# A change to a kernel

A Trainium2 kernel in raw Bass. Each change is traced through the code before it is run; then its result is given, and at the end why.

## The inputs

From the reference program:

~~~python
D_MODEL = 1024
BATCH = 1
SEQ = 512
DEPTH = 1
MLSTM_HEADS = 4
MLSTM_HEAD_DIM = D_MODEL // 8
MLSTM_WIDTH = MLSTM_HEADS * MLSTM_HEAD_DIM
HGRN_HEADS = 4
HGRN_HEAD_DIM = D_MODEL // 8
HGRN_WIDTH = HGRN_HEADS * HGRN_HEAD_DIM
MIX_WIDTH = MLSTM_WIDTH + HGRN_WIDTH
CONV_WIDTH = 4
MLSTM_CHUNK = 64
HGRN_CHUNK = 16
D_FF = ((8 * D_MODEL // 3 + 255) // 256) * 256
FFN_RESIDUAL_WEIGHT = 0.5
EPS = 1e-6
N_MOD = 9
M_NEG = -1e30
PROJ_SPLITS = [MLSTM_WIDTH, MLSTM_WIDTH, MLSTM_WIDTH, MLSTM_WIDTH, 2 * MLSTM_HEADS,
               HGRN_WIDTH, HGRN_WIDTH, HGRN_WIDTH, HGRN_WIDTH]
PROJ_WIDTH = sum(PROJ_SPLITS)
PROJ_IDX = list(np.cumsum(PROJ_SPLITS)[:-1])
DEPTH_2 = 2
N_MIXERS = 2
D_FF_2 = 4 * D_MODEL
NORM_EPS = 1e-6
GLA_HEADS = 4
GLA_DK = D_MODEL // 2 // GLA_HEADS
GLA_DV = D_MODEL // GLA_HEADS
GLA_GATE_RANK = 16
GLA_TAU = 16.0
GLA_CHUNK = 64
GLA_IN = 2 * GLA_HEADS * GLA_DK + 2 * D_MODEL + GLA_GATE_RANK
DIFF_HEADS = 8
DIFF_DV = 2 * DIFF_DH
Q_BLOCK = 128
def setup_inputs(seed=0):
    out = dict(first_inputs(seed))
    for name, value in second_inputs(seed + 1).items():
        if name != "x":
            out[name + "_2"] = value
    return out
def setup_inputs(seed=0):
    import zlib
    import numpy as np
    out = dict(_drawn_inputs(seed))
    spreads = {}
    factors = {'ffn1_pre_g': 4.922,
     'ffn1_post_g': 6.568,
     'mix_pre_g': 2.886,
     'mix_post_g': 3.35,
     'mlstm_conv_b': 64.0,
     'mlstm_norm_g': 20.392,
     'hgrn_lb_logits': 2.69,
     'hgrn_norm_g': 4.793,
     'ffn2_pre_g': 5.425,
     'ffn2_post_g': 7.495,
     'gla_b_a_2': 4.99,
     'gla_b_r_2': 8.0,
     'gla_norm_g_2': 5.782,
     'diff_lambda_2': 2.817,
     'diff_subln_g_2': 6.263}
    for name, (base, spread) in spreads.items():
        noise = np.random.default_rng([zlib.crc32(name.encode()), seed]).standard_normal(out[name].shape)
        drawn = base * np.exp(spread * noise) if base else spread * noise
        out[name] = __import__('jax').numpy.asarray(drawn.astype(out[name].dtype))
    for name, factor in factors.items():
        out[name] = (out[name] * factor).astype(out[name].dtype)
    return out
~~~

## The kernel

This version passes the check below. Parts that the changes do not touch are left out, as marked.

~~~python
import math
from collections import deque
from contextlib import ExitStack
import numpy as np
import concourse.bass as bass
from concourse import mybir
S = 512
D = 1024
NT = D // 128
EPS = 1e-6
NRAW = 6
NW = 4
NTMP = 8
FFN_GROUPS = (8, 6, 8)
ADA_PLAN = [((2, 4, 3, 5, 7, 6, 8), None, "ffn1_up2"), ((10, 9, 11, 13, 12), "ffn2_up0", "ffn2_up2"),
            ((14, 16, 15, 17, 19, 18), "mlp0_up0", "mlp0_up3"), ((20,), "mlp1_up0", "mlp1_up1")]
BIG = 1e30
# ... lines 18 to 24 stand in the diff
    ("mix_pre_g", 8), ("mix_post_g", 8), ("mlstm_conv_w", 32), ("mlstm_conv_b", 8),
    ("mlstm_norm_g", 4), ("hgrn_lb_logits", 8), ("hgrn_norm_g", 4), ("ffn2_pre_g", 8),
# ... lines 27 to 33 stand in the diff
QK_ORDER = (0, 4, 1, 5, 2, 6, 3, 7)
LEVELS = [1, 2, 4, 8, 16, 32, 64]
ALL_LEVELS = LEVELS + [128, 256]
# ... lines 37 to 39 left out
    at, out = 0, {}
# ... lines 41 to 44 left out
def constants():
    c = np.zeros((128, NCONST), np.float32)
    i = np.arange(128)
    c[:, IDENT:IDENT + 128] = np.eye(128)
    c[:, ONES:ONES + 128] = 1.0
    for g in (0, 64):
        for d in range(8):
            c[g + d + 8, PERM + g + d] = -1.0
            c[g + d, PERM + g + d + 8] = 1.0
            c[g + d, INVF_C] = c[g + d + 8, INVF_C] = INV_FREQ[d]
    c[:, CAUS:CAUS + 128] = np.where(i[None, :] < i[:, None], BIG, 0.0)
# ... lines 56 to 61 stand in the diff
    m[:, 7, :] = (i[:, None] // 64 == i[None, :] // 64) & (i[:, None] <= i[None, :])
    for n, h in enumerate(LEVELS):
        s, t = i[:, None], i[None, :]
        m[:, n, :] = (s // (2 * h) == t // (2 * h)) & (s % (2 * h) < h) & (t % (2 * h) >= h)
    return c, m.reshape(128, 1024).astype(np.uint8)
class Signals:
    def __init__(self, make):
        self.make, self.sem, self.count, self.at, self.emptied = make, {}, {}, {}, {}
# ... lines 70 to 72 left out
    def up(self, kind, *key, bank=None):
        if kind not in self.sem:
            self.sem[kind] = self.make("s_" + kind)
        n = self.count[kind] = self.count.get(kind, 0) + 1
        if self.rehearsal:
            assert (kind, key) not in self.at, (kind, key)
            self.at[kind, key] = n
            if bank is not None:
                self.emptied[bank] = (kind, key)
        assert self.at[kind, key] == n, (kind, key)
        return self.sem[kind], 1
    def on(self, kind, *key):
        if self.rehearsal:
            return None, 1
        return self.sem[kind], self.at[kind, key]
class Banks:
# ... lines 89 to 92 left out
        self.turn, self.before = deque(range(len(self.tiles))), {}
# ... lines 94 to 97 left out
        before, self.before[b], self.of[key] = self.before.get(b), key, b
        return self.tiles[b], before
    def let_go(self, key):
        self.turn.append(self.of[key])
    def at(self, *key):
        return self.tiles[self.of.get(key, 0)]
# ... lines 104 to 109 left out
    def wait_ge(self, sem, value):
        if sem is None:
            return
        if self.seen.get(sem.name, 0) < value:
            self.seen[sem.name] = value
            self.engine.wait_ge(sem, value)
class Rehearsal:
    def matmul(self, *operands, **settings):
        return self
# ... lines 119 to 130 left out
def plan(k, dram):
    lin, ada, marks = [], {}, {}
# ... lines 133 to 136 left out
    def add(name, tag, width=1024):
# ... lines 138 to 167 left out
    ada[3] = [x for n in range(4) for x in ada.pop(n, [])]
# ... lines 169 to 180 left out
        self.k, self.e, self.w, self.sig, self.u, self.ahead = k, e, Once(e), k.sig, 0, deque()
# ... lines 182 to 185 left out
class Pe(Engine):
    def bank(self, *key, hold=False):
        tile, before = self.k.banks.take(key, hold)
        if before is not None and not self.sig.rehearsal:
            self.w.wait_ge(*self.sig.on(self.sig.emptied[before][0], *self.sig.emptied[before][1]))
        return tile
    def linear(self, tag, x, order=range(8), kts=None):
        w, sig, e, k = self.w, self.sig, self.e, self.k
        xh, xl, lo, st = x
# ... lines 195 to 198 left out
        for kt in order:
# ... lines 200 to 202 left out
    def three(self, out, u, kt, xh, xl, first, last):
# ... lines 204 to 208 left out
        mm = e.matmul(out, wl, xh, start=False, stop=last)
        if last:
            mm.then_inc(*self.sig.up("lin", u))
    def pair(self, tags, x, hi, order=range(8), hook_at=None, hook=None):
        w, sig, e, k = self.w, self.sig, self.e, self.k
        xh, xl, lo, st = x
        us = [self.count(tag) for tag in tags]
        outs = [self.bank("u", u) for u in us]
        order = list(order)
        for kt in order:
            if kt == hook_at:
                hook()
            w.wait_ge(*sig.on(hi, *st, kt))
            for u, out in zip(us, outs):
                w.wait_ge(*sig.on("wlo", u))
                c = slice(128 * kt, 128 * kt + 128)
                e.matmul(out, k.whi[:, u % NW, c], xh[:, kt, :], start=kt == order[0], stop=False)
                e.matmul(out, k.wlo[:, u % NW, c], xh[:, kt, :], start=False, stop=False)
        for u, out in zip(us, outs):
            for kt in order:
                w.wait_ge(*sig.on(lo, *st, kt))
                mm = e.matmul(out, k.whi[:, u % NW, 128 * kt:128 * kt + 128], xl[:, kt, :], start=False,
                              stop=kt == order[-1])
            mm.then_inc(*sig.up("lin", u))
    def tokens(self, tag, x):
        w, sig, e, k = self.w, self.sig, self.e, self.k
        xh, xl, lo, st = x
        outs = [self.bank("t", self.u, j) for j in range(4)]
        for kp in range(4):
            u = self.count(tag)
            w.wait_ge(*sig.on("wlo", u))
            for j in range(4):
                for k2 in range(2):
                    kt = 2 * kp + k2
                    w.wait_ge(*sig.on(lo, *st, kt))
                    c, t = slice(512 * k2, 512 * k2 + 512), slice(128 * j, 128 * j + 128)
                    wh, wl = k.whi[:, u % NW, c], k.wlo[:, u % NW, c]
                    e.matmul(outs[j], xh[:, kt, t], wh, start=kt == 0, stop=False)
                    e.matmul(outs[j], xl[:, kt, t], wh, start=False, stop=False)
                    mm = e.matmul(outs[j], xh[:, kt, t], wl, start=False, stop=kt == 7)
# ... lines 249 to 255 stand in the diff
        outs = [self.bank("u", u) for u in us]
        def high(kt, group):
            w.wait_ge(*sig.on(hi, *st, kt))
            c = slice(128 * kt, 128 * kt + 128)
            for u in group:
                w.wait_ge(*sig.on("wlo", u))
                out = outs[u - us[0]]
                e.matmul(out, k.whi[:, u % NW, c], xh[:, kt, :], start=kt == 0, stop=False)
                e.matmul(out, k.wlo[:, u % NW, c], xh[:, kt, :], start=False, stop=False)
        def low(kt, u):
            w.wait_ge(*sig.on(lo, *st, kt))
            mm = e.matmul(outs[u - us[0]], k.whi[:, u % NW, 128 * kt:128 * kt + 128], xl[:, kt, :], start=False,
                          stop=kt == NT - 1)
            if kt == NT - 1:
                mm.then_inc(*sig.up("lin", u))
        for n in range(NT + lag):
# ... lines 272 to 293 stand in the diff
        self.w.wait_ge(self.k.s_cst, 16)
        if before is not None and not self.sig.rehearsal:
            self.w.wait_ge(*self.sig.on(self.sig.emptied[before][0], *self.sig.emptied[before][1]))
        for _ in range(n):
            self.e.matmul(out, self.k.ones, self.k.cst[:, 0:S], start=True, stop=True)
    def column(self, out, col, sq, first, last):
        for j in range(4):
            mm = self.e.matmul(out[:, col + j:col + j + 1], sq[:, 128 * j:128 * j + 128], self.k.one,
                               start=first and j == 0, stop=last and j == 3)
        return mm
# ... lines 304 to 315 left out
        w, sig, k = self.w, self.sig, self.k
# ... lines 317 to 332 left out
    def spread(self, key, cols, col):
        e, k = self.e, self.k
        out = self.bank(*key)
        for j in range(4):
            mm = e.matmul(out[:, 128 * j:128 * j + 128], cols[:, col + j:col + j + 1].to_broadcast([128, 128]), k.ident,
                          start=True, stop=True)
        mm.then_inc(*self.sig.up("spread", *key))
    def root(self, st, warm=2):
# ... lines 341 to 346 left out
    def ffn(self, st, counts, gated):
        k = self.k
        y = (k.yhi, k.ylo, "ylo", (st,))
        def up(g):
            tag, n = f"{st}_up{g}", counts[g] * (2 if gated else 1)
# ... lines 352 to 361 stand in the diff
            a = (k.ahi[st][g % 2], k.alo[st][g % 2], "alo", (st, g))
            for n in range(NT):
                self.linear(f"{st}_dn{g}", a, kts=counts[g])
# ... lines 365 to 367 left out
            down(g - 1)
        down(len(counts) - 1)
        if gated:
# ... lines 371 to 379 stand in the diff
            out = self.bank("sc", st, h, n)
            for j in range(4):
                c = slice(128 * j, 128 * j + 128)
                mm = e.matmul(out[:, c], kk[:, h, c], q[:, h, c], start=True, stop=True)
            mm.then_inc(*sig.up("score", st, h, n))
# ... lines 385 to 389 left out
        for n, hh in enumerate(k.levels[st]):
            for h in range(4):
# ... lines 392 to 398 left out
                if hh == 128:
                    e.matmul(out[:, 0:128], kk[:, h, 0:128], q[:, h, 128:256], start=True, stop=True)
                    mm = e.matmul(out[:, 128:256], kk[:, h, 256:384], q[:, h, 384:512], start=True, stop=True)
                else:
                    e.matmul(out[:, 0:256], kk[:, h, 0:128], q[:, h, 256:512], start=True, stop=True)
                    mm = e.matmul(out[:, 256:512], kk[:, h, 128:256], q[:, h, 256:512], start=True, stop=True)
                mm.then_inc(*sig.up("score", st, h, n))
            bg()
    def mix_values(self, st, i, h, vals, col):
        w, sig, e, k = self.w, self.sig, self.e, self.k
# ... lines 409 to 412 left out
        at = 0
        for j in range(4):
            v = vals[:, j, col:col + 128]
            mm = e.matmul(out[:, 128 * j:128 * j + 128], v, attd[:, h, j, :], start=j == 0, stop=j == 3)
# ... lines 417 to 420 left out
        mm.then_inc(*sig.up("mixv", st, i))
    def mix(self):
        w, sig, e, k = self.w, self.sig, self.e, self.k
# ... lines 424 to 431 left out
        def bg():
# ... lines 433 to 438 left out
            elif i == 9:
# ... lines 440 to 444 left out
                for j in range(4):
                    mm = e.matmul(out[:, 16 + 4 * j:20 + 4 * j], bsum[0:4, 128 * j:128 * j + 128],
                                  k.cst[0:4, IDENT:IDENT + 4], start=True, stop=True)
                mm.then_inc(*sig.up("gsel", "col"))
# ... lines 449 to 475 left out
        def outputs(h):
            X = k.Xs[h % 2]
# ... lines 478 to 484 left out
            for j in range(4):
                for i in range(j, 4):
                    a, r = STARTS[j] + 128 * (i - j), 4 * h + i
                    mm = e.matmul(den[:, r:r + 1], X[:, a:a + 128], k.one, start=i == j == 0, stop=j == 3)
# ... lines 489 to 537 left out
        w, sig, e, k = self.w, self.sig, self.e, self.k
# ... lines 539 to 582 left out
    def diff(self):
        w, sig, e, k = self.w, self.sig, self.e, self.k
# ... lines 585 to 599 left out
        def turn(n):
            h, kind = divmod(n, 3)
            if kind == 2:
                out = self.bank("vt", h)
                w.wait_ge(*sig.on("vcopy", h))
                for j in range(4):
                    c = slice(128 * j, 128 * j + 128)
                    mm = e.transpose(out[:, c], k.tm(7)[:, c], k.ident)
# ... lines 608 to 614 left out
        for n, kt in k.d_before[0:4]:
# ... lines 616 to 618 left out
        for n, kt in k.d_before[4:8]:
# ... lines 620 to 622 left out
        for n, kt in k.d_before[8:]:
            part(n, kt)
        def softmaxes(s, h, i):
# ... lines 626 to 629 left out
            for c in range(2):
                rows = slice(64 * c, 64 * c + 64)
                e.matmul(outs[c][:, 0:wd], k.dq[rows, h, 128 * i:128 * i + 128], k.dk[rows, h, 0:wd],
                         start=True, stop=True).then_inc(*sig.up("dscore", s, c))
        def turned(s, h, i):
            out = self.bank("dt", s)
            w.wait_ge(*sig.on("dcomb", s))
            for j in range(i + 1):
                c = slice(128 * j, 128 * j + 128)
                mm = e.transpose(out[:, c], k.dp[:, s % 3, 0, c], k.ident)
            mm.then_inc(*sig.up("dturn", s))
        def values(s, h, i):
# ... lines 642 to 644 left out
            for j in range(i + 1):
                mm = e.matmul(out[:, 128 * i:128 * i + 128], k.dvals[:, j, 128 * h:128 * h + 128],
                              k.daT[:, s % 2, 128 * j:128 * j + 128], start=j == 0, stop=j == i)
            mm.then_inc(*sig.up("dval", s))
# ... lines 649 to 681 left out
        for n, kt in k.d_parts[34]:
            part(n, kt)
        norm_columns(7)
        for n, kt in k.d_parts[35]:
# ... lines 686 to 695 left out
    def program(self):
        k = self.k
        self.w.wait_ge(k.s_cst, 16)
# ... lines 699 to 706 stand in the diff
        self.gla()
        self.root("gla")
        self.ffn("mlp0", [8] * 4, False)
# ... lines 710 to 714 left out
class Act(Engine):
# ... lines 716 to 718 left out
    def prep_to(self, u):
        k, w = self.k, self.w
        while self.ready <= min(u, len(k.lin) - 1):
            n = self.ready
            width = k.lin[n][3]
            slot, times = k.slot("lin", n)
            w.wait_ge(k.s_raw[slot], 16 * times)
            if n >= NW:
                w.wait_ge(*self.sig.on("lin", n - NW))
            self.e.activation(k.whi[:, n % NW, 0:width], k.raw[:, slot, 0:width],
                              k.ACT.Copy).then_inc(*self.sig.up("whi", n))
            self.ready += 1
    def unit(self, tag):
        u = self.ahead.popleft() if self.ahead else self.count(tag)
        self.prep_to(u + NW - 1)
        return u
    def four(self, tags):
        self.ahead.extend([self.count(tag) for tag in tags])
        self.prep_to(self.ahead[0] + NW)
    def pair(self, tags, hook=None):
        us = [self.count(tag) for tag in tags]
# ... lines 740 to 744 left out
    def tokens(self, tag, kind, first, dst):
        us = [self.count(tag) for _ in range(4)]
        self.prep_to(us[0] + NW + 1)
        for j in range(4):
            self.w.wait_ge(*(self.sig.on("tok", us[0], j) if j < 3 else self.sig.on("lin", us[3])))
            self.e.activation(dst(j), self.k.banks.at("t", us[0], j), self.k.ACT.Copy).then_inc(
                *self.sig.up(kind, first[0], first[1] + j, bank=("t", us[0], j)))
        self.prep_to(us[0] + NW + 2)
    def ready_root(self):
        self.w.wait_ge(self.k.s_cst, 16)
        self.e.activation(self.k.stat[:, 16:17], self.k.eps, self.k.ACT.Sqrt)
    def square(self, kind, key, dst, src):
        self.e.activation(dst, src, self.k.ACT.Square).then_inc(*self.sig.up(kind, *key))
# ... lines 758 to 763 left out
    def bridge_square(self, st, n, z):
        k, w, sig = self.k, self.w, self.sig
# ... lines 766 to 771 left out
        w.wait_ge(*sig.on("coef", st + "z"))
        self.e.activation(k.tm(6 if n == 0 else 7)[:, 0:S], z, k.ACT.Square, scale=k.coef[:, 8 + n:9 + n]).then_inc(
# ... lines 774 to 784 left out
    def prenorm(self, st, sums, v_shift):
        k, w, sig = self.k, self.w, self.sig
        self.prep_to(self.u + NW - 1)
# ... lines 788 to 794 left out
        for n in range(NT):
            w.wait_ge(*sig.on("scaled", st, n))
            w.wait_ge(*sig.on("mod", v_shift))
            self.e.activation(k.yhi[:, n, :], k.tm(n)[:, 0:S], k.ACT.Identity,
                              bias=k.mod[:, 8 * v_shift + n:8 * v_shift + n + 1]).then_inc(*sig.up("yhi", st, n))
    def first_norm(self):
        k, w, sig = self.k, self.w, self.sig
# ... lines 802 to 811 stand in the diff
        before = []
        def up(g):
            for i in range(counts[g]):
                tag, first = f"{st}_up{g}", (g, i) == (0, 0)
                if first:
                    self.four([tag] * 4)
                u = self.unit(tag)
                buf = k.tm(len(before) % 4)[:, 0:S]
                w.wait_ge(*sig.on("lin", u))
                if len(before) >= 4:
                    w.wait_ge(*sig.on("alo", *before[-4]))
                before.append((st, g, i))
                e.activation(buf, k.banks.at("u", u), fn).then_inc(*sig.up("hid", st, g, i, bank=("u", u)))
                if gated:
                    self.unit(tag)
                w.wait_ge(*sig.on("hid2", st, g, i))
                if g >= 2 and i == 0:
                    w.wait_ge(*sig.on("lin", k.last[f"{st}_dn{g - 2}"]))
                e.activation(k.ahi[st][g % 2][:, i, :], buf, k.ACT.Copy).then_inc(*sig.up("ahi", st, g, i))
        def down(g):
            for n in range(NT):
                u = self.unit(f"{st}_dn{g}")
                if gated and g == 0:
                    w.wait_ge(*sig.on("lin", u))
                    e.activation(k.yac[st][:, n, :], k.banks.at("u", u), k.ACT.Copy).then_inc(
                        *sig.up("yac", st, n, bank=("u", u)))
                if g == len(counts) - 1:
                    if n == NT - 1:
                        self.prep_to(self.u + NW - 2)
# ... lines 841 to 850 left out
    def to_y(self, st, n, src, *ready):
        self.w.wait_ge(*self.sig.on(*ready))
        hi, _ = self.k.x_in(st, n)
        self.e.activation(hi, d4(src) if len(hi.shape) == 3 else src, self.k.ACT.Copy).then_inc(
            *self.sig.up("yhi", st, n))
    def decay(self, st, bg):
        k, w, sig, e = self.k, self.w, self.sig, self.e
        bg()
        for n, hh in enumerate(k.levels[st]):
            for h in range(4):
# ... lines 861 to 864 left out
                if hh == 128:
                    e.activation(atto[:, h, 0:128], bank[:, 0:128], k.ACT.Copy)
                    e.activation(atto[:, h, 640:768], bank[:, 128:256], k.ACT.Copy).then_inc(
                        *sig.up("atto", st, h, n, bank=("sc", st, h, n)))
                else:
                    e.activation(atto[:, h, 128:640], bank, k.ACT.Copy).then_inc(
                        *sig.up("atto", st, h, n, bank=("sc", st, h, n)))
            bg()
    def mix(self):
        k, w, sig, e, F = self.k, self.w, self.sig, self.e, self.k.ACT
# ... lines 875 to 881 left out
        e.activation(gts[0:8, 0:S], k.banks.at("u", u)[0:8, :], F.Identity,
                     bias=k.pc("mlstm_gate_b", 0, 1, 8)).then_inc(*sig.up("gts", bank=("u", u)))
        w.wait_ge(*sig.on("ada", 8, 7))
        e.dma_start(k.crow[:, :], k.dram["c_2"]).then_inc(k.s_c, 16)
        for i in range(4):
            u = self.unit("hq")
            w.wait_ge(*sig.on("lin", u))
            if i == 3:
                w.wait_ge(k.s_c, 32)
                e.activation(k.crow[:, :], k.crow[:, :], F.Silu).then_inc(*sig.up("crow", 1))
# ... lines 892 to 987 left out
        us = self.pair(["wout", "wout"], mlstm_normed)
# ... lines 989 to 996 left out
    def gla(self):
        k, w, sig, e, F = self.k, self.w, self.sig, self.e, self.k.ACT
# ... lines 999 to 1025 left out
        for half in range(2):
# ... lines 1027 to 1058 left out
        us = self.pair(["go", "go"], lambda: heads_normed(1))
# ... lines 1060 to 1064 left out
    def diff(self):
        k, w, sig, e, F = self.k, self.w, self.sig, self.e, self.k.ACT
        self.four(["dqkv"] * 4)
        def copied(n, u):
            h, kind = divmod(n, 3)
            w.wait_ge(*sig.on("lin", u))
            if kind == 2:
                if h:
                    w.wait_ge(*sig.on("vt", h - 1))
                e.activation(k.tm(7)[:, 0:S], k.banks.at("u", u), F.Copy).then_inc(
# ... lines 1075 to 1079 left out
            e.activation(k.tm(4 + m % 3)[:, 0:S], k.banks.at("u", u), F.Copy).then_inc(
                *sig.up("dcopy", m, bank=("u", u)))
        def values_turned(h):
            w.wait_ge(*sig.on("vt", h))
            e.activation(k.dvals[:, :, 128 * h:128 * h + 128], d4(k.banks.at("vt", h)), F.Copy).then_inc(
# ... lines 1085 to 1092 left out
        e.activation(k.cosr[:, :], kf, F.Sin, bias=k.cst[:, HPI_C:HPI_C + 1], scale=-1.0).then_inc(*sig.up("dtrig", 2))
# ... lines 1094 to 1096 left out
        for n, kt in k.d_before:
# ... lines 1098 to 1102 left out
        def head(h):
            w.wait_ge(*sig.on("dval", 4 * h + 3))
            e.activation(k.dq[:, h, :], k.banks.at("do", h), F.Copy).then_inc(*sig.up("ho", "d", h, bank=("do", h)))
# ... lines 1106 to 1109 left out
        for s in range(34):
# ... lines 1111 to 1123 left out
            if 1 <= s < 33:
# ... lines 1125 to 1128 left out
                e.activation(k.daT[:, (s - 1) % 2, 0:wd], k.banks.at("dt", s - 1)[:, 0:wd], F.Copy).then_inc(
# ... lines 1130 to 1132 left out
            if s == 30:
                self.prep_to(k.first["do"] + 3)
# ... lines 1135 to 1150 left out
    def program(self):
        k, w, sig, e = self.k, self.w, self.sig, self.e
        for n in range(0, NT, 2):
# ... lines 1154 to 1165 stand in the diff
        self.prenorm("mix", "ffn1h", 3)
        self.mix()
        self.prenorm("ffn2", "mixh", 6)
        self.ffn("ffn2", FFN_GROUPS, True)
# ... lines 1170 to 1178 left out
class Dve(Engine):
# ... lines 1180 to 1182 left out
    def prep_to(self, u):
        k, w, sig, e, ALU = self.k, self.w, self.sig, self.e, self.k.ALU
        place = k.place["lin", min(u, len(k.lin) - 1)]
        while self.pos <= place:
            n = self.pos
            self.pos += 1
            kind, what = k.stream[n]
            raw = k.raw[:, n % NRAW, :]
            if kind == "lin":
                for v in k.complete.get(what - 4, []):
                    self.need(v)
                width = k.lin[what][3]
                w.wait_ge(*sig.on("whi", what))
                e.tensor_tensor(k.wlo[:, what % NW, 0:width], raw[:, 0:width], k.f(k.whi[:, what % NW, 0:width]),
                                ALU.subtract).then_inc(*sig.up("wlo", what))
            else:
                self.ada(*what)
    def ada(self, v, n):
        k, w, sig = self.k, self.w, self.sig
        at = 8 * v + n
        if v < 2:
            raw = k.first_ada[v][n]
            w.wait_ge(k.s_first[n], 32)
        else:
            slot, times = k.slot("ada", (v, n))
            raw = k.raw[:, slot, :]
            w.wait_ge(k.s_raw[slot], 16 * times)
        w.wait_ge(*sig.on("crow", 0 if v < 9 else 1))
        self.e.scalar_tensor_tensor(raw, raw, 1.0, k.crow[:, :], k.ALU.mult, k.ALU.mult,
                                    accum_out=k.mod[:, at:at + 1]).then_inc(*sig.up("ada", v, n))
    def need(self, v):
# ... lines 1214 to 1218 left out
        self.w.wait_ge(*self.sig.on("ada", v, 7))
        self.w.wait_ge(k.s_par, 16)
        self.e.tensor_tensor(k.mod[:, 8 * v:8 * v + 8], k.mod[:, 8 * v:8 * v + 8], bias,
                             k.ALU.add).then_inc(*self.sig.up("mod", v))
# ... lines 1223 to 1226 left out
    def four(self, tags):
        self.ahead.extend([self.count(tag) for tag in tags])
        self.prep_to(self.ahead[0] + NW)
    def pair(self, tags, hook=None):
        us = [self.count(tag) for tag in tags]
# ... lines 1232 to 1236 left out
    def tokens(self, tag):
        us = [self.count(tag) for _ in range(4)]
# ... lines 1239 to 1246 left out
    def prenorm(self, st, sums, g, v_shift, v_scale):
        k, w, sig, e, ALU = self.k, self.w, self.sig, self.e, self.k.ALU
        A = k.coef[:, 0:8]
# ... lines 1250 to 1252 left out
        w.wait_ge(*sig.on("mod", v_scale))
        e.scalar_tensor_tensor(A, k.mod[:, 8 * v_scale:8 * v_scale + 8], 1.0, g, ALU.add,
                               ALU.mult).then_inc(*sig.up("coef", st))
        R = k.banks.at("R", sums)
        def scaled(n):
            e.scalar_tensor_tensor(k.tm(n)[:, 0:S], k.h[:, n, :], A[:, n:n + 1], R, ALU.mult, ALU.mult).then_inc(
                *sig.up("scaled", st, n, bank=("R", sums) if n == 7 else None))
        def low(n):
            w.wait_ge(*sig.on("yhi", st, n))
            e.scalar_tensor_tensor(k.ylo[:, n, :], k.tm(n)[:, 0:S], k.mod[:, 8 * v_shift + n:8 * v_shift + n + 1],
                                   k.f(k.yhi[:, n, :]), ALU.add, ALU.subtract).then_inc(*sig.up("ylo", st, n))
        w.wait_ge(*sig.on("spread", "R", sums))
        w.wait_ge(*sig.on("coef", st))
# ... lines 1266 to 1271 left out
    def first_norm(self, g):
        k, w, sig, e, ALU = self.k, self.w, self.sig, self.e, self.k.ALU
        A, one = k.coef[:, 0:8], k.coef[:, 8:16]
        w.wait_ge(k.s_par, 16)
        e.tensor_scalar(one, k.pc("ada_b", 8, 8), 1.0, None, ALU.add).then_inc(*sig.up("bias1"))
        w.wait_ge(*sig.on("sq", "start", 0))
        for n in range(1, NT):
            w.wait_ge(*sig.on("sq", "start", n))
# ... lines 1280 to 1286 stand in the diff
        R = k.banks.at("R", "start")
        def low(n):
# ... lines 1289 to 1315 stand in the diff
        k = self.k
        self.need(v_gate)
        self.w.wait_ge(*self.sig.on("mod", v_gate))
        self.e.scalar_tensor_tensor(k.coef[:, 8:16], k.mod[:, 8 * v_gate:8 * v_gate + 8], half, g, k.ALU.mult,
                                    k.ALU.mult).then_inc(*self.sig.up("coef", st + "z"))
    def add(self, st, n, buf):
        k, w, sig = self.k, self.w, self.sig
# ... lines 1323 to 1325 left out
    def bridge_product(self, st, n, z):
        k, w, sig = self.k, self.w, self.sig
        if n >= 2:
            w.wait_ge(*sig.on("dsum", st, n - 1))
        w.wait_ge(*sig.on("coef", st + "z"))
        self.e.scalar_tensor_tensor(k.tm(0 if n == 0 else 1)[:, 0:S], z, k.coef[:, 8 + n:9 + n], k.h[:, n, :],
# ... lines 1332 to 1335 left out
    def bridge(self, st, nx, z, g, v_shift, v_scale):
        k, w, sig, e, ALU = self.k, self.w, self.sig, self.e, self.k.ALU
        A, C = k.coef[:, 0:8], k.coef[:, 8:16]
        r, total, t, two = k.rs[:, 0:4], k.rs[:, 8:12], k.rs[:, 12:16], k.banks.at("S2", st)
        self.need(v_scale)
        w.wait_ge(*sig.on("mod", v_scale))
        e.scalar_tensor_tensor(A, k.mod[:, 8 * v_scale:8 * v_scale + 8], 1.0, g, ALU.add,
                               ALU.mult).then_inc(*sig.up("coef", nx))
        self.need(v_shift)
        self.prep_to(self.u + NW - 1)
# ... lines 1346 to 1362 left out
        def scaled(n):
            w.wait_ge(*sig.on("hp" if n else "hv", st, n))
            w.wait_ge(*sig.on("coef", nx))
            w.wait_ge(*sig.on("spread", "R", st + "h"))
            e.scalar_tensor_tensor(k.tm(n)[:, 0:S], k.h[:, n, :], A[:, n:n + 1], R2, ALU.mult, ALU.mult).then_inc(
                *sig.up("scaled", nx, n, bank=("R", st + "h") if n == 7 else None))
        def low(n):
            w.wait_ge(*sig.on("yhi", nx, n))
            e.scalar_tensor_tensor(k.ylo[:, n, :], k.tm(n)[:, 0:S], k.mod[:, 8 * v_shift + n:8 * v_shift + n + 1],
                                   k.f(k.yhi[:, n, :]), ALU.add, ALU.subtract).then_inc(*sig.up("ylo", nx, n))
# ... lines 1373 to 1385 left out
    def gated(self, st, g, n, u, v_gate):
        k, w = self.k, self.w
        self.need(v_gate)
        w.wait_ge(*self.sig.on("mod", v_gate))
# ... lines 1390 to 1393 left out
    def ffn(self, st, counts, gated, v_gate, post_g=None):
        k, w, sig, e, ALU = self.k, self.w, self.sig, self.e, self.k.ALU
        at = 0
        def up(g):
            nonlocal at
            for i in range(counts[g]):
                tag, first = f"{st}_up{g}", (g, i) == (0, 0)
                if first:
                    self.four([tag] * 4)
                buf = k.tm(at % 4)[:, 0:S]
                at += 1
                u = self.unit(tag)
                if gated:
                    u = self.unit(tag)
                    w.wait_ge(*sig.on("lin", u))
                w.wait_ge(*sig.on("hid", st, g, i))
                e.tensor_tensor(buf, buf, k.banks.at("u", u) if gated else buf, ALU.mult).then_inc(
                    *sig.up("hid2", st, g, i, bank=("u", u) if gated else None))
                w.wait_ge(*sig.on("ahi", st, g, i))
                e.tensor_tensor(k.alo[st][g % 2][:, i, :], buf, k.f(k.ahi[st][g % 2][:, i, :]),
                                ALU.subtract).then_inc(*sig.up("alo", st, g, i))
# ... lines 1415 to 1442 left out
    def to_y(self, st, n, src):
        self.w.wait_ge(*self.sig.on("yhi", st, n))
        hi, lo = self.k.x_in(st, n)
# ... lines 1446 to 1448 left out
        k, w, sig, e, ALU = self.k, self.w, self.sig, self.e, self.k.ALU
# ... lines 1450 to 1484 left out
    def mix(self):
        k, w, sig, e, ALU = self.k, self.w, self.sig, self.e, self.k.ALU
# ... lines 1487 to 1558 left out
        def scored(h):
            W, X = k.Ws[h % 2], k.Xs[h % 2]
# ... lines 1561 to 1623 left out
        us = self.pair(["wout", "wout"], mlstm_normed)
# ... lines 1625 to 1632 left out
    def gla(self):
        k, w, sig, e, ALU = self.k, self.w, self.sig, self.e, self.k.ALU
# ... lines 1635 to 1689 left out
        us = self.pair(["go", "go"], lambda: heads_normed(1))
# ... lines 1691 to 1693 left out
        k, w, sig, e, ALU = self.k, self.w, self.sig, self.e, self.k.ALU
# ... lines 1695 to 1734 left out
        for n, kt in k.d_before:
# ... lines 1736 to 1792 left out
    def program(self):
        k, w, sig, e, pc = self.k, self.w, self.sig, self.e, self.k.pc
# ... lines 1795 to 1813 left out
class Pool(Engine):
    def squares(self, st):
        k, w, sig = self.k, self.w, self.sig
# ... lines 1817 to 1825 left out
        k, w, sig, ALU = self.k, self.w, self.sig, self.k.ALU
# ... lines 1827 to 1831 left out
                self.e.tensor_tensor(acc, acc, k.tm(total + 1)[:, 0:S], ALU.add).then_inc(*sig.up(kind + "add", st, n))
# ... lines 1833 to 1836 left out
        k, w, sig = self.k, self.w, self.sig
# ... lines 1838 to 1857 left out
    def program(self):
        k, w, sig, e, ALU = self.k, self.w, self.sig, self.e, self.k.ALU
# ... lines 1860 to 1872 left out
        self.bridge("ffn2")
# ... lines 1874 to 1888 left out
        self.squares("mlp1")
class Sp(Engine):
    def program(self):
# ... lines 1892 to 1904 stand in the diff
            slot = n % NRAW
            if n < 4:
                continue
            if n >= NRAW:
# ... lines 1909 to 1911 left out
                else:
                    w.wait_ge(*sig.on("ada", *what0))
            if kind == "ada":
                v, i = what
                src = k.dram["ada"][v, i] if v < 9 else k.dram["ada_2"][v - 9, i]
                e.dma_start(k.raw[:, slot, :], src).then_inc(k.s_raw[slot], 16)
                continue
            name, i, tag, width = k.lin[what]
            e.dma_start(k.raw[:, slot, 0:width], k.dram[name][i]).then_inc(k.s_raw[slot], 16)
            if what == 4:
                e.dma_start(k.msk[:, :, :].rearrange("p n t -> p (n t)"), k.dram["msk"]).then_inc(k.s_msk, 16)
            if what == k.first["ga"] + NW - 1:
                w.wait_ge(*sig.on("ylo", "gla", 0))
                e.dma_start(k.tm(0)[0:16, 0:S], k.dram["a2"]).then_inc(k.s_a2, 16)
            if what == k.first["dqkv"] + NW - 1:
                w.wait_ge(*sig.on("ylo", "diff", 0))
                e.dma_start(k.tm(0)[:, 0:S].bitcast(k.i32), k.dram["pos"]).then_inc(k.s_pos, 16)
# ... lines 1929 to 1933 left out
def build_program(nc, dram, out):
# ... lines 1935 to 1937 left out
    k.dram, k.out, k.i32 = dram, out, mybir.dt.int32
    k.ALU, k.ACT, k.AX = mybir.AluOpType, mybir.ActivationFunctionType, mybir.AxisListType
    k.f = lambda ap: ap.bitcast(fp32)
    with ExitStack() as ctx:
        def sb(name, shape, dt=fp32, stack=ctx):
            return stack.enter_context(nc.sbuf_tensor(name, shape, dt))
        def sem(name):
            return ctx.enter_context(nc.semaphore(name))
        k.h = sb("h_sb", [128, NT, S])
        k.yhi = sb("yhi", [128, NT, S], f32r)
# ... lines 1948 to 1951 left out
        k.cst = sb("cst", [128, NCONST])
        k.msk = sb("msk", [128, 8, 128], u8)
        k.par = sb("par", [128, NP])
        k.mod = sb("mod", [128, 168])
        k.crow = sb("crow", [128, 1024])
        k.sil = sb("sil", [128, 8])
        k.coef = sb("coef", [128, 16])
# ... lines 1959 to 1966 left out
        k.banks = Banks([ctx.enter_context(nc.psum_tensor(f"bank{i}", [128, S], fp32))[:, :] for i in range(8)])
# ... lines 1968 to 1971 left out
                    k.yac[st] = sb(f"{st}_y", [128, NT, S], fp32, s)
                k.ahi[st] = [sb(f"{st}_ahi{i}", [128, counts[i], S], f32r, s) for i in range(2)]
                k.alo[st] = [sb(f"{st}_alo{i}", [128, counts[i], S], f32r, s) for i in range(2)]
# ... lines 1975 to 1980 stand in the diff
            k.vals = sb("vals", [128, 4, S], fp32, s)
            k.hq = sb("hq", [128, 4, S], fp32, s)
# ... lines 1983 to 1993 left out
        hidden("ffn2", FFN_GROUPS)
# ... lines 1995 to 2020 left out
        k.s_first = [sem(f"s_first{n}") for n in range(NT)]
        k.s_a2, k.s_pos, k.s_c = sem("s_a2"), sem("s_pos"), sem("s_c")
        k.sig = Signals(sem)
        k.ident = k.cst[:, IDENT:IDENT + 128]
        k.ones = k.cst[:, ONES:ONES + 128]
        k.one = k.cst[:, ONES:ONES + 1]
        k.eps = k.cst[:, EPS_C:EPS_C + 1]
        k.pc = lambda name, i=0, n=1, p=128: k.par[0:p, offs[name] + i:offs[name] + i + n]
# ... lines 2029 to 2035 left out
        one, two = ([(n + i, kt) for kt in range(7) for i in range(2)] for n in (24, 26))
# ... lines 2037 to 2070 left out
def by_feature(w):
    k, n = w.shape
    return w.reshape(k // 128, 128, n // 128, 128).transpose(2, 1, 0, 3).reshape(n // 128, 128, k)
# ... lines 2074 to 2076 left out
def lay_out(x):
    d = {}
    offs, n_par = param_offsets()
    par = np.zeros((128, n_par), np.float32)
# ... lines 2081 to 2088 left out
    d["par"] = par
    d["cst"], d["msk"] = constants()
    d["x"] = x["x"][0].T.reshape(8, 128, S).transpose(1, 0, 2)
# ... lines 2092 to 2098 stand in the diff
    for b in ("ffn1", "ffn2"):
        gate, up, down = (x[f"{b}_w_{p}"][0] for p in ("gate", "up", "down"))
        for g in range(3):
            c = slice(128 * sum(FFN_GROUPS[:g]), 128 * sum(FFN_GROUPS[:g + 1]))
            a, u = by_feature(gate[:, c]), by_feature(up[:, c])
            d[f"{b}_up{g}"] = np.stack([a, u], 1).reshape(-1, 128, 1024)
            d[f"{b}_dn{g}"] = by_feature(down[c])
    w = x["w_in"][0]
    d["w_mqk"] = by_feature(w[:, 0:1024])
    d["w_mif"] = by_feature(w[:, 2048:2176])
    d["w_mv"] = by_rows(w[:, 1024:1536])
    d["w_mo"] = by_feature(w[:, 1536:2048])
    d["w_hq"] = by_feature(w[:, 2056:2568])
    d["w_hf"] = by_feature(w[:, 2568:3080])
    d["w_hi"] = by_rows(w[:, 3080:3592])
    d["w_hg"] = by_feature(w[:, 3592:4104])
    d["w_wout"] = by_feature(x["w_out"][0])
    w = x["gla_w_in_2"][0]
    d["w_gq"] = by_feature(w[:, 0:512])
    d["w_gk"] = by_feature(w[:, 512:1024])
    d["w_gv"] = by_rows(w[:, 1024:2048])
    d["w_gr"] = by_feature(w[:, 2048:3072])
    d["w_ga"] = by_feature(np.concatenate([w[:, 3072:3088], w[:, 0:112]], 1))
    d["w_go"] = by_feature(x["gla_w_o_2"][0])
    w = x["diff_w_in_2"][0]
    d["w_dqkv"] = np.stack([by_feature(w[:, 1024 * i:1024 * i + 1024]) for i in range(3)], 1).reshape(24, 128, 1024)
    d["w_do"] = by_feature(x["diff_w_o_2"][0])
# ... lines 2126 to 2132 left out
def kernel(**inputs):
# ... lines 2134 to 2137 left out
    dram, feed = {}, {}
    for name, a in arrays.items():
        feed[f"in_{name}"] = a
        dram[name] = nc.dram_tensor(f"in_{name}", a.shape, mybir.dt.from_np(a.dtype), kind="ExternalInput").ap()
# ... lines 2142 to 2145 left out
~~~

## The check

Each version is built for the chip and then run in the instruction-level simulator with its race detector on. The run must end, and the outputs must be finite and agree with the reference within bounds. A version can fail by a data race, a semaphore race, a deadlock, NaN or inf, wrong values, a read of memory that it has not written, or a refusal by the build. The simulator fills memory that was never written with NaN and refuses most reads of bytes that still belong to an earlier tile.

## Change 1, to the kernel above

~~~diff
--- before.py
+++ after.py
@@ -18,7 +18,6 @@
 LAMBDA_INIT = 0.8 - 0.6 * math.exp(-0.3)
 MAGIC = 12582912.0
 PI_A, PI_B, PI_C = 6.28125, 2029 / 2**20, 2 * math.pi - 6.28125 - 2029 / 2**20
-SHIFTS = range(1, 5)
 INV_FREQ = np.power(np.float32(500000.0), -np.arange(0, 16, 2, dtype=np.float32) / np.float32(16)).astype(np.float32)
 PARAMS = [
     ("c", 8), ("ada_b", 72), ("ada_b_2", 96), ("ffn1_pre_g", 8), ("ffn1_post_g", 8),
@@ -27,7 +26,7 @@
     ("ffn2_post_g", 8), ("norm_g_2", 32), ("gla_b_a_2", 4), ("gla_b_r_2", 8), ("gla_norm_g_2", 2),
     ("diff_subln_g_2", 1), ("final_g_2", 8), ("mlstm_gate_b", 1), ("diff_lambda_2", 256),
 ]
-IDENT, ONES, PERM, CAUS, CNEG, INVF_C, EPS_C, HPI_C, SEL_C, NCONST = 0, 128, 256, 384, 512, 640, 641, 642, 643, 647
+IDENT, ONES, PERM, CAUS, CNEG, INVF_C, EPS_C, HPI_C, SEL_C, PART_C, NCONST = 0, 128, 256, 384, 512, 640, 641, 642, 643, 647, 648
 MIX_ORDER = [("mif", 0, 1), ("hq", 0, 4), ("hf", 0, 4), ("hi", 0, 4)]
 MIX_ORDER += [("mqk", i, i + 1) for i in (0, 4, 1, 5, 2, 6, 3, 7)]
 MIX_ORDER += [("mv", 0, 4), ("hg", 0, 4), ("mo", 0, 4), ("wout", 0, 8)]
@@ -56,6 +55,7 @@
     c[:, CNEG:CNEG + 128] = np.where(i[None, :] > i[:, None], -BIG, 0.0)
     c[:, EPS_C] = EPS
     c[:, HPI_C] = math.pi / 2
+    c[:, PART_C] = 1 / 32
     for h in range(4):
         c[4 + h, SEL_C + h] = 1.0
     m = np.zeros((128, 8, 128), np.float32)
@@ -249,7 +249,7 @@
                 if kp == 3 and j < 3:
                     mm.then_inc(*sig.up("tok", u - 3, j))
             mm.then_inc(*sig.up("lin", u))
-    def four(self, tags, x, hi, lag=0, before=None):
+    def four(self, tags, x, hi, lag=0, before=None, between=None):
         w, sig, e, k = self.w, self.sig, self.e, self.k
         xh, xl, lo, st = x
         us = [self.count(tag) for tag in tags]
@@ -272,22 +272,35 @@
             if before:
                 before(n)
             for kt, group in ((n, us[0:2]), (n - lag, us[2:4])) if lag else ((n, us),):
+                if between and group[0] > us[0]:
+                    between(n)
                 if not 0 <= kt < NT:
                     continue
                 high(kt, group)
                 for u in group:
                     for at in range(max(kt - 1, 0), kt if kt < NT - 1 else NT):
                         low(at, u)
-    def shift(self, n):
+    def first_rows(self, n):
         w, sig, k = self.w, self.sig, self.k
-        out = k.banks.at("shift", n % 3) if n > 3 else self.bank("shift", n % 3, hold=True)
-        if n > 3:
-            w.wait_ge(*sig.on("mod0", n - 3))
+        out = k.banks.at("rows")
         w.wait_ge(k.s_first[n], 32)
         w.wait_ge(*sig.on("sil"))
-        for kt in range(8):
-            mm = self.e.matmul(out[:, n:n + 1], k.first_ada[0][n][:, 128 * kt:128 * kt + 128], k.sil[:, kt:kt + 1],
-                               start=kt == 0, stop=kt == 7)
+        if n > 2:
+            w.wait_ge(*sig.on("row", n - 2))
+        for v in range(2):
+            c = slice(256 * (n % 2) + 128 * v, 256 * (n % 2) + 128 * v + 128)
+            for kt in range(8):
+                q = slice(32 * (kt % 4), 32 * (kt % 4) + 32)
+                mm = self.e.matmul(out[q, c], k.sil[:, kt:kt + 1].to_broadcast([128, 32]),
+                                   k.first_ada[v][n][:, 128 * kt:128 * kt + 128], start=kt < 4, stop=kt >= 4)
+        mm.then_inc(*sig.up("rows", n))
+    def first_columns(self, n):
+        w, sig, k = self.w, self.sig, self.k
+        out = k.banks.at("vec")
+        w.wait_ge(*sig.on("row", n))
+        for v in range(2):
+            mm = self.e.matmul(out[:, 8 * v + n:8 * v + n + 1], k.first_row[:, n % 2, v, :],
+                               k.cst[:, PART_C:PART_C + 1], start=True, stop=True)
         mm.then_inc(*sig.up("vec", n))
     def warm(self, n):
         out, before = self.k.banks.next()
@@ -352,10 +365,12 @@
             done = 0
             if g == 0:
                 done = 4
-                self.four([tag] * 4, y, "yhi", 0 if st == "ffn2" else 3, self.shift_ahead if st == "ffn1" else None)
-            if st == "ffn1" and g == 0:
-                for i in range(3):
-                    k.banks.let_go(("shift", i))
+                if st == "ffn1":
+                    self.four([tag] * 4, y, "yhi", 2, self.rows_ahead, self.columns_ahead)
+                    k.banks.let_go(("rows",))
+                    k.banks.let_go(("vec",))
+                else:
+                    self.four([tag] * 4, y, "yhi", 0 if st == "ffn2" else 3)
             for _ in range(done, n):
                 self.linear(tag, y)
         def down(g):
@@ -371,9 +386,12 @@
             self.bridge(st)
         else:
             self.totals_end(st)
-    def shift_ahead(self, n):
-        if n + 2 in SHIFTS[2:]:
-            self.shift(n + 2)
+    def rows_ahead(self, n):
+        if 1 <= n < NT - 1:
+            self.first_rows(n + 1)
+    def columns_ahead(self, n):
+        if 1 <= n < NT - 1:
+            self.first_columns(n + 1)
     def decay(self, st, q, kk, bg):
         w, sig, e, k = self.w, self.sig, self.e, self.k
         def scores(h, n):
@@ -699,8 +717,10 @@
         self.warm(8)
         self.totals("start")
         self.root("start", 0)
-        for n in SHIFTS[0:2]:
-            self.shift(n)
+        self.bank("rows", hold=True)
+        self.bank("vec", hold=True)
+        self.first_rows(1)
+        self.first_columns(1)
         self.ffn("ffn1", FFN_GROUPS, True)
         self.mix()
         self.ffn("ffn2", FFN_GROUPS, True)
@@ -802,10 +822,22 @@
         self.root("start")
         for n in range(NT):
             self.prep_to((0, 1, 1, 2, 3, 3, 3, 3)[n])
+            if n == 0:
+                self.first_row(1)
             w.wait_ge(*sig.on("scaled", "ffn1", n))
             w.wait_ge(*sig.on("mod0", n))
             self.e.activation(k.yhi[:, n, :], k.tm(n)[:, 0:S], k.ACT.Identity,
                               bias=k.mod[:, n:n + 1]).then_inc(*sig.up("yhi", "ffn1", n))
+            if 1 <= n < NT - 1:
+                self.first_row(n + 1)
+    def first_row(self, n):
+        k, half = self.k, 256 * (n % 2)
+        self.w.wait_ge(*self.sig.on("rows", n))
+        if n > 2:
+            self.w.wait_ge(*self.sig.on("vec", n - 2))
+        self.e.activation(k.first_row[:, n % 2, :, :].rearrange("p v f -> p (v f)"),
+                          k.banks.at("rows")[:, half:half + 256], k.ACT.Copy).then_inc(
+            *self.sig.up("row", n, bank=("rows",) if n == 7 else None))
     def ffn(self, st, counts, gated):
         k, w, sig, e = self.k, self.w, self.sig, self.e
         fn = k.ACT.Silu if gated else k.ACT.Relu
@@ -1154,12 +1186,11 @@
             e.dma_start(k.h[:, n, :], k.dram["x"][:, n, :]).then_inc(k.s_tile[n], 16)
         w.wait_ge(k.s_par, 16)
         e.activation(k.sil[:, 0:8], k.pc("c", 0, 8), k.ACT.Silu).then_inc(*sig.up("sil"))
+        w.wait_ge(k.s_c, 16)
+        e.activation(k.crow[:, :], k.crow[:, :], k.ACT.Silu).then_inc(*sig.up("crow", 0))
+        self.ready_root()
         for n in range(NT):
             w.wait_ge(k.s_tile[n], 16)
-            if n == 7:
-                w.wait_ge(k.s_c, 16)
-                e.activation(k.crow[:, :], k.crow[:, :], k.ACT.Silu).then_inc(*sig.up("crow", 0))
-                self.ready_root()
             self.square("sq", ("start", n), k.tm(n)[:, 0:S], k.h[:, n, :])
         self.first_norm()
         self.ffn("ffn1", FFN_GROUPS, True)
@@ -1280,7 +1311,6 @@
             self.add("start", n, k.tm(n)[:, 0:S])
         self.ada(1, 0)
         self.ada(0, 0)
-        self.ada(1, 1)
         self.root("start")
         e.tensor_copy(k.rs[:, 8:12], k.banks.at("S", "start")[:, 0:4]).then_inc(
             *sig.up("ssum", "start", bank=("S", "start")))
@@ -1289,27 +1319,25 @@
             w.wait_ge(*sig.on("yhi", "ffn1", n))
             e.scalar_tensor_tensor(k.ylo[:, n, :], k.tm(n)[:, 0:S], k.mod[:, n:n + 1], k.f(k.yhi[:, n, :]), ALU.add,
                                    ALU.subtract).then_inc(*sig.up("ylo", "ffn1", n))
+        vec = k.banks.at("vec")
         for n in range(NT):
             w.wait_ge(*sig.on("bias1"))
-            w.wait_ge(*sig.on("ada", 1, n))
-            e.scalar_tensor_tensor(A[:, n:n + 1], k.mod[:, 8 + n:9 + n], one[:, n:n + 1], g[:, n:n + 1], ALU.add,
-                                   ALU.mult).then_inc(*sig.up("coef", "ffn1", n))
-            pe = n in SHIFTS
-            w.wait_ge(*(sig.on("vec", n) if pe else sig.on("ada", 0, n)))
-            e.tensor_tensor(k.mod[:, n:n + 1], k.banks.at("shift", n % 3)[:, n:n + 1] if pe else k.mod[:, n:n + 1],
-                            k.pc("ada_b", n), ALU.add).then_inc(
-                *sig.up("mod0", n, bank=("shift", n % 3) if pe and n > 1 else None))
+            if n:
+                w.wait_ge(*sig.on("vec", n))
+            else:
+                w.wait_ge(*sig.on("ada", 1, 0))
+                w.wait_ge(*sig.on("ada", 0, 0))
+            e.scalar_tensor_tensor(A[:, n:n + 1], vec[:, 8 + n:9 + n] if n else k.mod[:, 8:9], one[:, n:n + 1],
+                                   g[:, n:n + 1], ALU.add, ALU.mult).then_inc(*sig.up("coef", "ffn1", n))
+            e.tensor_tensor(k.mod[:, n:n + 1], vec[:, n:n + 1] if n else k.mod[:, 0:1], k.pc("ada_b", n),
+                            ALU.add).then_inc(*sig.up("mod0", n, bank=("vec",) if n == 7 else None))
             w.wait_ge(*sig.on("spread", "R", "start"))
             w.wait_ge(*sig.on("coef", "ffn1", n))
             e.scalar_tensor_tensor(k.tm(n)[:, 0:S], k.h[:, n, :], A[:, n:n + 1], R, ALU.mult, ALU.mult).then_inc(
                 *sig.up("scaled", "ffn1", n, bank=("R", "start") if n == 7 else None))
             if n == 0:
                 self.prep_to(0)
-            if n + 2 not in SHIFTS and n + 2 < NT:
-                self.ada(0, n + 2)
             low(n)
-            if n + 2 < NT:
-                self.ada(1, n + 2)
             if n < 4:
                 self.prep_to((1, 1, 2, 3)[n])
     def coefficients(self, st, g, v_gate, half):
@@ -1892,13 +1920,13 @@
         k, w, sig, e = self.k, self.w, self.sig, self.e
         e.dma_start(k.par[:, :], k.dram["par"]).then_inc(k.s_par, 16)
         e.dma_start(k.cst[:, :], k.dram["cst"]).then_inc(k.s_cst, 16)
+        e.dma_start(k.crow[:, :], k.dram["c"]).then_inc(k.s_c, 16)
         for n in range(1, NT, 2):
             e.dma_start(k.h[:, n, :], k.dram["x"][:, n, :]).then_inc(k.s_tile[n], 16)
-        e.dma_start(k.crow[:, :], k.dram["c"]).then_inc(k.s_c, 16)
         for n in range(NT):
-            e.dma_start(k.first_ada[1][n], k.dram["ada"][1, n]).then_inc(k.s_first[n], 16)
-            src = k.dram["ada_0"][n - SHIFTS[0]] if n in SHIFTS else k.dram["ada"][0, n]
-            e.dma_start(k.first_ada[0][n], src).then_inc(k.s_first[n], 16)
+            for v in (1, 0):
+                src = k.dram["ada_0"][v, n - 1] if n else k.dram["ada"][v, 0]
+                e.dma_start(k.first_ada[v][n], src).then_inc(k.s_first[n], 16)
             for u in ((), (0, 1), (), (2,), (3,), (), (), ())[n]:
                 e.dma_start(k.raw[:, u, :], k.dram["ffn1_up0"][u]).then_inc(k.s_raw[u], 16)
         for n, (kind, what) in enumerate(k.stream):
@@ -1975,6 +2003,7 @@
         with ExitStack() as s:
             first = sb("first", [128, 2, NT, 1024], fp32, s)
             k.first_ada = [[first[:, v, n, :] for n in range(NT)] for v in range(2)]
+            k.first_row = sb("first_row", [128, 2, 2, 128], fp32, s)
         hidden("ffn1", FFN_GROUPS)
         with ExitStack() as s:
             k.mqk = sb("mqk", [128, 8, S], fp32, s)
@@ -2092,7 +2121,7 @@
     d["pos"] = np.broadcast_to(x["positions_2"].reshape(1, S), (128, S))
     d["a2"] = x["gla_w_a2_2"][0]
     w = x["ada_w"][0]
-    d["ada_0"] = by_feature(w[:, 128 * SHIFTS[0]:128 * SHIFTS[-1] + 128])
+    d["ada_0"] = np.stack([by_feature(w[:, 1024 * v + 128:1024 * v + 1024]) for v in range(2)])
     d["ada"] = w.T.reshape(9, 8, 128, 1024)
     d["ada_2"] = x["ada_w_2"].transpose(0, 2, 1).reshape(12, 8, 128, 1024)
     d["c"], d["c_2"] = (np.broadcast_to(x[name].reshape(1, D), (128, D)) for name in ("c", "c_2"))
~~~

### Trace

1. The diff in order.
- SHIFTS goes; PART_C = 647 is a new column of `cst`, NCONST becomes 648, and the column holds 1/32.
- `Pe.four` gains `between`, called per group when `group[0] > us[0]`.
- `shift` becomes `first_rows(n)` (PSUM bank "rows", four 32-partition quadrants, half `n % 2`, signal "rows") and `first_columns(n)` (bank "vec", columns n and 8+n, signal "vec").
- `Pe.ffn` for ffn1 calls `four` with lag 2 instead of 3, with both hooks, then lets go of both banks.
- `rows_ahead` and `columns_ahead` act for n = 1..6 on n+1.
- `Pe.program` takes both banks and issues rows 1 and columns 1.
- `Act.first_norm` gains `first_row(1)` at n = 0 and `first_row(n+1)` after yhi n; it copies PSUM to the new SBUF buffer `first_row`.
- `Act.program` moves the crow Silu and `ready_root` earlier.
- `Dve.first_norm` drops most `ada` calls and reads A and shift inputs from "vec" for n >= 1.
- `Sp` moves the crow DMA and loads both vectors from a re-laid `ada_0`.
- `first_row` is allocated at 2 KiB per partition; `d["ada_0"]` becomes [2, 7, 128, 1024].

2. Values of `first_rows`. `by_feature` puts the contraction index on partitions and `128*kt + feature` on columns, so `first_ada[v][n][:, 128*kt:...]` is [k, feature]. The stationary `k.sil[:, kt:kt+1].to_broadcast([128, 32])` gives 32 identical output rows. kt 0..3 start quadrants 0..3, and kt 4..7 add to the same quadrants, covering all eight tiles once. `first_columns` sums 128 partitions times 1/32, so each of four partials counts once. The arithmetic is right, and 896 features divide into 7 tiles for n-1 = 0..6.

3. Do the starts destroy anything in the "rows" bank? The Trainium skill's PSUM page says a first matmul clears the written bits of the whole bank over the quadrants it writes, not the data. Within one v, kt 0..3 hit four different quadrants, and kt 4..7 follow before the next start. v = 1 clears bits of v = 0 columns that are already finished. The other half is finished too. No sum is lost.

4. Can PE write "rows" half 0 while ScalarE reads half 1? The bank is shared, and `first_rows(n)` itself only waits on row n-2. But `first_columns(n-1)`, earlier on PE, has `w.wait_ge(*sig.on("row", n))` for its own index, so row n-1 is complete before rows n. Example: columns 2 at trip 1 waits row 2; rows 3 comes at trip 2. Closed by that wait.

5. Can PE write "vec" while VectorE reads it? columns n+1 at trip n comes after `high(n, us[0:2])`, which waits yhi n. ScalarE raises yhi n after waiting "scaled" n and "mod0" n, and "scaled" n follows the coef n wait. Both VectorE reads are therefore done. Ordered.

6. SBUF `first_row`: ScalarE writes slot n%2 after "vec" n-2; PE reads it after "row" n. The two slots alternate safely. The new bias column PART_C is loaded with `cst`, waited on at the start of `Pe.program`.

7. Now the ordering across engines, since PE blocks inside trips. us = [0, 1, 2, 3] for the first four units. PE with lag 2:
- before the loop: rows 1, columns 1.
- n = 0: no hook; group (0,1) kt 0; group (2,3) kt -2, skipped.
- n = 1: rows 2; group (0,1) kt 1 (yhi 1); columns 2; kt -1 skipped.
- n = 2: rows 3; group (0,1) kt 2 (yhi 2); columns 3; then group (2,3) with kt = 0.
- n = 3: `before(3)` issues rows 4.
At n = 2 the last item runs `high(0, [2, 3])`, whose loop has `w.wait_ge(*sig.on("wlo", u))` for u = 2 and u = 3.

8. Who raises wlo 3, and when? VectorE, in `self.prep_to((1, 1, 2, 3)[n])` at n = 3, which waits `sig.on("whi", what)` with what = 3. ScalarE raises whi 3 in `self.prep_to((0, 1, 1, 2, 3, 3, 3, 3)[n])`, first reaching 3 at n = 4. At n = 3 the argument is 2, and the loop `while self.ready <= min(u, ...)` stops after unit 2.

9. What does ScalarE do between? At n = 2's end: `first_row(3)`, waits rows 3, met by PE's trip 2. At n = 3: prep_to(2), raising whi 2; waits scaled 3 and mod0 3, which need vec 3 from columns 3, issued by PE before group (2,3). yhi 3 is raised. Then `if 1 <= n < NT - 1: self.first_row(n + 1)` calls `first_row(4)`, with `self.w.wait_ge(*self.sig.on("rows", n))` for n = 4.

10. Rows 4 is issued only by `rows_ahead(3)`, at the head of PE's trip 3. PE's queue is still in trip 2, waiting for wlo 3. The cycle: PE trip 2 waits wlo 3; VectorE waits whi 3; ScalarE must pass `first_row(4)` before prep_to(3); `first_row(4)` waits rows 4; rows 4 stands behind PE's wait. Each stream is in order, so nothing breaks it.

11. Could whi 3 come sooner? The other ScalarE prep calls, `unit`, `four` and so on, belong to `ffn` and the parts after it, which follow `first_norm` in `program`. The printed `Act.program` makes no prep call before it. `Act.root` and the constructor are left out, but the table beginning at 0 fits a ready count of 0. Could VectorE raise wlo 3 without whi 3? Its printed branch waits for it. Would lag 3 have mattered? Then group (2,3) would begin at trip 3 after rows 4, and ScalarE could pass to n = 4; the printed change passes 2.

12. Remaining places. The rehearsal only numbers signals in order and does not see a circular wait. VectorE still computes ada(1,0) and ada(0,0), and n = 0 waits on both. s_first[n] receives two DMAs of 16 and every wait is for 32. `ScalarE` crow Silu waits s_c >= 16 before VectorE uses it. Memory under `first_row` is reused later by the hidden buffers, which PE's order in ffn1 covers as far as printed.

13. Weighing: values, banks and slots close, the bank sharing by the "row" and "yhi" waits. The cycle of steps 7 to 10 holds on every schedule because each link is a wait on an in-order stream. The forecast is that the run stops with PE waiting on wlo 3, VectorE on whi 3 and ScalarE on rows 4.

Verdict before the run: it deadlocks (chance of passing: 5 in 100).

### Result

The version deadlocked.

~~~text
DeadlockException: Deadlock detected!
simulate(): machine quiescent with 54 timeline(s) still parked — deadlock:
  core 0 I-11506: parked on SemWait { wait: SyncWait { sync_type: semaphore, id: 130, ant_name: Some("s_rows"), wait_mode: sem_ge_imm, wait_value: Some(4), wait_reg: None }, receive_overhead_ns: 4 }
  core 0 I-14063: parked on SemWait { wait: SyncWait { sync_type: semaphore, id: 151, ant_name: Some("s_whi"), wait_mode: sem_ge_imm, wait_value: Some(4), wait_reg: None }, receive_overhead_ns: 7 }
  core 0 I-159: parked on SemWait { wait: SyncWait { sync_type: semaphore, id: 194, ant_name: Some("s_wlo"), wait_mode: sem_ge_imm, wait_value: Some(4), wait_reg: None }, receive_overhead_ns: 29 }
[cut]
~~~

## Trying a fix

Steps 7 to 10 found it: s_rows 4 is ScalarE in first_row(4), s_whi 4 VectorE awaiting unit 3, s_wlo 4 PE in trip 2. A repair can raise whi 3 before that row wait; ScalarE's table does so and keeps lag 2.

~~~diff
--- before.py
+++ after.py
@@ -822,5 +822,5 @@
         self.root("start")
         for n in range(NT):
-            self.prep_to((0, 1, 1, 2, 3, 3, 3, 3)[n])
+            self.prep_to((0, 1, 1, 3, 3, 3, 3, 3)[n])
             if n == 0:
                 self.first_row(1)
~~~

ScalarE now raises whi 2 and 3 at n = 3, before yhi 3 and first_row(4). VectorE needs only vec 3, which PE issued before group (2, 3), so it can raise wlo 3 and PE reaches rows 4. Raw slot 3 is loaded without a wait and whi slot 3 has no earlier unit. No count or space changes. A fault in the quadrant matmuls that the deadlock hid is the remaining risk, and a smaller one. Chance of passing: 88 in 100.

The patched version passed the check.

The run confirms that unit 3's whi at n = 3 breaks the cycle, and that nothing hidden fails the check; the patched version was not run on a chip. It cures the fault and keeps lag 2. It gives up an overlap: yhi 3 now stands behind the load of raw slot 3. The forecast's "VectorE needs only vec 3" is false: `low(3)` also waits for yhi 3, and its preparation for whi 3.

## Why change 1 failed

The deciding rule is from the code: each stream meets its waits in order, so the whi that PE's trip 2 needs has to come ahead of a ScalarE wait on rows of a later trip. The passing kernel had lag 3 and no ScalarE wait on `rows`; its last shift was issued at n = 2, ahead of units 2 and 3. The waits are real semaphore waits, so a chip would hang too; not run.

The trace in hindsight. The forecast was right, and steps 7 to 10 decided it. A name in step 6 is wrong: `PART_C` is no bias but the moving operand of the matmuls in `first_columns`. Step 11 rested on left-out lines, the constructor and `Act.root`, for a ready count of 0; VectorE's parked wait shows that whi 3 had not come. Step 12 judged the reuse of `first_row` memory from the printed lines alone; the deadlocked run does not reach it. The patched version keeps that buffer and the "rows" and "vec" banks, and passes the simulator.

To carry over. When a change shortens the lag between groups of matmuls or adds a wait of another engine on work that PE issues per trip, list for each trip which prepared weights PE waits for, and check that the preparing engine raises them before its own wait on a later PE trip.
